# A change to a kernel

A Trainium2 kernel in Tile for eight cores. Each change is traced through the code before it is run; then its result is given, and at the end why.

## The inputs

From the reference program:

~~~python
D_MODEL = 2048
BATCH = 1
SEQ = 256
DEPTH = 1
DEC_BATCH = 1
DEC_SEQ = 512
PAST_LEN = 128
H_A = 8
DK_A = 128
DV_A = 128
W_A = H_A * DV_A
CONV_DIM = 2 * H_A * DK_A + H_A * DV_A
KCONV = 5
CHUNK = 64
H_B = 8
Q_LORA = 1536
KV_LORA = 512
D_NOPE = 128
D_ROPE = 64
DV_B = 128
W_B = H_B * DV_B
Q_BLOCK = 128
ROPE_THETA = 10000.0
EPS = 1e-6
IN_SPLITS = (CONV_DIM, W_A, H_A, H_A, H_A, H_A, Q_LORA, KV_LORA, D_ROPE, W_B, D_MODEL, D_MODEL)
N_IN = sum(IN_SPLITS)
kernel_name = 'hybrid_gdn_mla_gated_encoder'
_drawn_inputs = setup_float32
def setup_float32(seed: int = 0) -> dict:
    key = jax.random.key(0)
    ks = jax.random.split(key, 24)
    nrm = lambda k, shape, fan: jax.random.normal(k, shape, jnp.float32) * (fan ** -0.5)
    gain = lambda k, shape: 1.0 + 0.02 * jax.random.normal(k, shape, jnp.float32)
    def dt_bias(k):
        dt = jnp.exp(jax.random.uniform(k, (DEPTH, H_A), jnp.float32) * (math.log(0.1) - math.log(0.001)) + math.log(0.001))
        return dt + jnp.log(-jnp.expm1(-dt))
    def a_log(k):
        return jnp.log(jax.random.uniform(k, (DEPTH, H_A), jnp.float32, 1.0, 16.0))
    return {
        'x_prompt': jax.random.normal(ks[0], (BATCH, SEQ, D_MODEL), jnp.float32),
        'x_sample': jax.random.normal(ks[1], (DEC_BATCH, DEC_SEQ, D_MODEL), jnp.float32),
        'norm_in': gain(ks[2], (DEPTH, D_MODEL)),
        'w_in': nrm(ks[3], (DEPTH, D_MODEL, N_IN), D_MODEL),
        'conv_w': nrm(ks[4], (DEPTH, KCONV, CONV_DIM), KCONV),
        'a_log_f': a_log(ks[5]),
        'dt_bias_f': dt_bias(ks[6]),
        'a_log_b': a_log(ks[7]),
        'dt_bias_b': dt_bias(ks[8]),
        'o_norm_a': gain(ks[9], (DEPTH, DV_A)),
        'q_a_norm': gain(ks[10], (DEPTH, Q_LORA)),
        'w_q_b': nrm(ks[11], (DEPTH, Q_LORA, H_B * (D_NOPE + D_ROPE)), Q_LORA),
        'kv_a_norm': gain(ks[12], (DEPTH, KV_LORA)),
        'w_kv_b': nrm(ks[13], (DEPTH, KV_LORA, H_B * (D_NOPE + DV_B)), KV_LORA),
        'w_pa': nrm(ks[14], (DEPTH, W_A, D_MODEL), W_A),
        'w_pb': nrm(ks[15], (DEPTH, W_B, D_MODEL), W_B),
        'w_out': nrm(ks[16], (DEPTH, D_MODEL, D_MODEL), D_MODEL),
        'norm_f': gain(ks[17], (D_MODEL,)),
    }
def setup_float32(seed=0):
    import zlib
    import numpy as np
    out = dict(_drawn_inputs(seed))
    spreads = {}
    factors = {'norm_in': 5.514, 'o_norm_a': 28.193, 'q_a_norm': 8.0, 'kv_a_norm': 8.0, 'norm_f': 7.974}
    for name, (base, spread) in spreads.items():
        noise = np.random.default_rng([zlib.crc32(name.encode()), seed]).standard_normal(out[name].shape)
        drawn = base * np.exp(spread * noise) if base else spread * noise
        out[name] = __import__('jax').numpy.asarray(drawn.astype(out[name].dtype))
    for name, factor in factors.items():
        out[name] = (out[name] * factor).astype(out[name].dtype)
    return out
def setup_inputs():
    return {k: jnp.asarray(v).astype(jnp.bfloat16) for k, v in setup_float32(0).items()}
~~~

## The kernel

This version passes the check below.

~~~python
from contextlib import ExitStack
import ml_dtypes
import numpy as np
from concourse import bass, mybir
from concourse.libnrt import PhysicalAddress, get_dma_mask_from_physical, logical_to_physical_core_id
BF = mybir.dt.bfloat16
F32 = mybir.dt.float32
AF = mybir.ActivationFunctionType
ALU = mybir.AluOpType
AX = mybir.AxisListType.X
ET = mybir.EngineType
GROUP = [list(range(8))]
EPS = 1e-6
NT = 6
ALL = ("core_a", "core_b", "hbm")
SEGS = ((0, 256), (256, 512))
def input_shard_spec():
    return {
        "w_q_b": (None, None, ALL),
        "w_kv_b": (None, None, ALL),
        "w_pa": (None, None, ALL),
        "w_pb": (None, None, ALL),
        "w_out": (None, None, ALL),
        "a_log_f": (None, ALL),
        "a_log_b": (None, ALL),
        "dt_bias_f": (None, ALL),
        "dt_bias_b": (None, ALL),
        "norm_f": (ALL,),
    }
def _consts():
    i = np.arange(128)
    tri = np.stack([(i[:, None] <= i[None, :]), (i[:, None] >= i[None, :])]).astype(np.float32)
    lv = []
    for b in (1, 2, 4, 8, 16, 32, 64):
        j, c = i[:, None], i[None, :]
        same = (j // (2 * b)) == (c // (2 * b))
        f = same & ((j // b) % 2 == 0) & ((c // b) % 2 == 1)
        lv.append(np.stack([f, f.T]))
    lv = np.stack(lv).astype(np.float32)
    pos = np.concatenate([np.arange(256), np.arange(512)]).astype(np.float32)
    inv = (10000.0 ** (-np.arange(0, 64, 2, dtype=np.float32) / 64)).astype(np.float32)
    ang = pos[:, None] * inv[None, :]
    cs = np.stack([np.cos(ang), np.sin(ang)]).astype(np.float32)
    cs = cs.reshape(2, 6, 128, 32).transpose(2, 0, 1, 3).copy()
    return tri, lv, cs
def kernel(tc, ins, outs):
    nc = tc.nc
    with ExitStack() as es:
        pid = nc.partition_id()
        R = es.enter_context(tc.sbuf_pool(name="R", bufs=1))
        C = es.enter_context(tc.sbuf_pool(name="c", bufs=1))
        W = es.enter_context(tc.sbuf_pool(name="wk", bufs=1))
        RO = es.enter_context(tc.sbuf_pool(name="rot", bufs=2))
        PS = es.enter_context(tc.psum_pool(name="ps", bufs=3))
        es.enter_context(tc.manual_schedule(engines={ET.PE, ET.Activation, ET.DVE, ET.SP}))
        _body(tc, nc, ins, outs, pid, R, C, W, RO, PS)
def _body(tc, nc, ins, outs, pid, R, C, W, RO, PS):
    bf = ml_dtypes.bfloat16
    tri_np, lv_np, cs_np = _consts()
    cb = np.concatenate([np.eye(128, dtype=np.float32), lv_np.transpose(2, 0, 1, 3).reshape(128, 14 * 128),
                         tri_np.transpose(1, 0, 2).reshape(128, 256),
                         (tri_np.transpose(1, 0, 2).reshape(128, 256) - 1) * 30000], axis=1)
    cb_d = nc.inline_tensor(cb.astype(bf))
    cf_d = nc.inline_tensor(np.concatenate([tri_np.transpose(1, 0, 2).reshape(128, 256), cs_np.reshape(128, 384)], axis=1).copy())
    w_in = ins["w_in"][0]
    V, S, G, T, SY = nc.vector, nc.scalar, nc.gpsimd, nc.tensor, nc.sync
    K = 1024
    def psum(tag, shape, dt=F32, bufs=3):
        return PS.tile(shape, dt, tag=tag, name=tag, bufs=bufs)
    zer = C.tile([128, 512], BF, name="zer")
    G.memset(zer[:], 0.0)
    xs = R.tile([96, 2048], BF, offset=68 * K, name="xs")
    SY.dma_start(out=xs[0:32, :], in_=ins["x_prompt"][0, bass.ds(pid * 32, 32), :])
    SY.dma_start(out=xs[32:96, :], in_=ins["x_sample"][0, bass.ds(pid * 64, 64), :])
    cbt = C.tile([128, 128 + 1792 + 512], BF, name="cbt")
    SY.dma_start(out=cbt[:, 0:128], in_=cb_d[:, 0:128])
    ginb = C.tile([128, 16], BF, name="ginb")
    SY.dma_start(out=ginb[:], in_=ins["norm_in"].rearrange("o (k p) -> p (o k)", p=128))
    ident = cbt[:, 0:128]
    lv = cbt[:, 128:1920].rearrange("p (l d c) -> p l d c", l=7, d=2)
    trib = cbt[:, 1920:2176].rearrange("p (d c) -> p d c", d=2)
    mneg = cbt[:, 2176:2432].rearrange("p (d c) -> p d c", d=2)
    gin = C.tile([128, 16], F32, name="gin")
    def load_w(slot, off, cols=128):
        wt = R.tile([128, 16, cols], BF, offset=(24 + 4 * slot) * K, name=f"w{off}")
        SY.dma_start(out=wt[:], in_=w_in[:, bass.ds(pid * cols + off, cols)].rearrange("(k p) c -> p k c", p=128))
        return wt
    O_A, O_Q, O_R, O_GA, O_GB, O_MA, O_MB = 4096, 4128, 6176, 3072, 6240, 7264, 9312
    wk = load_w(0, 1024)
    ones = C.tile([128, 128], BF, name="ones")
    G.memset(ones[:], 1.0)
    onesf = C.tile([128, 128], F32, name="onesf")
    G.memset(onesf[:], 1.0)
    pidg = nc.gpsimd.partition_id()
    raws = []
    for s in range(3):
        rw = [R.tile([128, n + 4], BF, offset=108 * K + s * 1600 + sg * 544, name=f"raw{s}{sg}") for sg, (_, n) in enumerate(SEGS)]
        for sg, (_, n) in enumerate(SEGS):
            G.memset(rw[sg][:, 0:2], 0.0)
            G.memset(rw[sg][:, n + 2:n + 4], 0.0)
        raws.append(rw)
    xg = [R.tile([128, 8, 4, 96], BF, offset=6 * K * j, name=f"xg{j}") for j in range(4)]
    ss = C.tile([96, 2], F32, name="ss")
    rs = C.tile([96, 1], F32, name="rs")
    def xn(sg, k):
        return xg[k // 4][:, :, k % 4, 0:32] if sg == 0 else xg[k // 4][:, :, k % 4, 32:96]
    mhalf = C.tile([128, 16], F32, name="mhalf")
    G.memset(mhalf[:], -0.5)
    def rsqrt(out, in_, bias):
        if bias:
            G.tensor_scalar(out=out, in0=in_, scalar1=bias, scalar2=1.0, op0=ALU.add, op1=ALU.mult)
            in_ = out
        n = int(np.prod(out.shape[1:]))
        mh = mhalf[0:out.shape[0], 0:n]
        if len(out.shape) == 3:
            mh = mh.rearrange("p (a b) -> p a b", a=out.shape[1])
        G.tensor_tensor(out=out, in0=in_, in1=mh, op=ALU.pow)
    R2048 = float(np.sqrt(2048.0))
    warm = C.tile([128, 1], F32, name="warm")
    S.activation(out=warm[:], in_=zer[:, 0:1], func=AF.Exp)
    junk = [R.tile([96, 1024], BF, offset=(60 + 2 * j) * K, name=f"junk{j}") for j in range(2)]
    S.activation(out=junk[0][:], in_=xs[:, 0:1024], func=AF.Square, scale=1.0 / R2048, accum_out=ss[:, 0:1])
    V.tensor_tensor_reduce(out=junk[1][:], in0=xs[:, 1024:2048], in1=xs[:, 1024:2048], scale=1.0 / 2048, scalar=0.0,
                           op0=ALU.mult, op1=ALU.add, accum_out=ss[:, 1:2])
    V.scalar_tensor_tensor(out=rs[:], in0=ss[:, 0:1], scalar=EPS, in1=ss[:, 1:2], op0=ALU.add, op1=ALU.add)
    rsqrt(rs[:], rs[:], 0.0)
    V.tensor_copy(out=gin[:], in_=ginb[:])
    xsend = [R.tile([128, 4, 96], BF, offset=64 * K + 768 * j, name=f"xsend{j}") for j in range(4)]
    with tc.collective(replica_groups=GROUP, shared_outs=[x[:] for x in xg], sems=4) as cc:
        def xscale(j):
            V.tensor_scalar(out=xs[:, j * 512:(j + 1) * 512], in0=xs[:, j * 512:(j + 1) * 512], scalar1=rs[:], scalar2=None, op0=ALU.mult)
        pts = {}
        def xtr(j):
            pts[j] = psum("gd", [128, 4, 96], BF)
            for kk in range(4):
                T.transpose(pts[j][:, kk, :], xs[:, (4 * j + kk) * 128:(4 * j + kk + 1) * 128], ident[0:96, 0:96])
        xscale(0)
        xscale(1)
        xtr(0)
        for j in range(4):
            if j < 3:
                xtr(j + 1)
            pt = pts[j]
            for kk in range(2):
                k = 4 * j + kk
                S.activation(out=xsend[j][:, kk, :], in_=pt[:, kk, :], func=AF.Copy, scale=gin[:, k:k + 1])
            V.tensor_tensor(out=xsend[j][:, 2:4, :], in0=pt[:, 2:4, :],
                            in1=gin[:, 4 * j + 2:4 * j + 4].unsqueeze(2).broadcast_to((128, 2, 96)), op=ALU.mult)
            if j < 2:
                xscale(j + 2)
            if j == 3:
                gate = R.tile([128, 2], BF, offset=28 * K, name="gate")
                V.tensor_copy(out=gate[:], in_=xsend[3][:, 2, 0:2])
            inc = cc.remote_dma_broadcast_einops(xg[j][:].rearrange("p r k t -> p r (k t)"), xsend[j][:].rearrange("p k t -> p (k t)"),
                                                 remote_sem=cc.sems[j], repeat="R p f -> S p R f")
            cc.wait_inc(cc.sems[j], inc, acquire=[xg[j][:]])
    wq_a = R.tile([128, 16, 128], BF, offset=28 * K, name="wq_a")
    for h in range(2):
        SY.dma_start(out=wq_a[:, 8 * h:8 * h + 8, :],
                     in_=w_in[h * 1024:h * 1024 + 1024, bass.ds(pid * 128, 128)].rearrange("(k p) c -> p k c", p=128))
    cw = C.tile([128, 3, 5], BF, name="cw")
    cwf = C.tile([128, 3, 5], F32, name="cwf")
    for s in (1, 0, 2):
        SY.dma_start(out=cw[:, s, :], in_=ins["conv_w"][0][:, bass.ds(pid * 128 + s * 1024, 128)].rearrange("k c -> c k"))
    wabr = C.tile([128, 16, 96], BF, name="wabr")
    SY.dma_start(out=wabr[:, :, 0:64], in_=w_in[:, O_R:O_R + 64].rearrange("(k p) c -> p k c", p=128))
    SY.dma_start(out=wabr[:, :, 64:96], in_=w_in[:, O_A:O_A + 32].rearrange("(k p) c -> p k c", p=128))
    wv = load_w(2, 2048)
    wlat = load_w(3, O_Q, 256)
    SY.dma_start(out=cbt[:, 128:], in_=cb_d[:, 128:])
    cft = C.tile([128, 640], F32, name="cft")
    SY.dma_start(out=cft[:], in_=cf_d[:, :])
    tri = cft[:, 0:256].rearrange("p (d c) -> p d c", d=2)
    cs = cft[:, 256:640].rearrange("p (a t c) -> p a t c", a=2, t=NT)
    hp = C.tile([128, 4], F32, name="hp")
    hpb = C.tile([128, 4], BF, name="hpb")
    for n, k in enumerate(("a_log_f", "a_log_b", "dt_bias_f", "dt_bias_b")):
        SY.dma_start(out=hpb[:, n:n + 1], in_=ins[k].broadcast_to((128, 1)))
    onab = C.tile([128, 1], BF, name="onab")
    SY.dma_start(out=onab[:], in_=ins["o_norm_a"].rearrange("o p -> p o"))
    lgain = C.tile([128, 16], BF, name="lgain")
    SY.dma_start(out=lgain[:, 0:12], in_=ins["q_a_norm"].rearrange("o (k p) -> p (o k)", p=128))
    SY.dma_start(out=lgain[:, 12:16], in_=ins["kv_a_norm"].rearrange("o (k p) -> p (o k)", p=128))
    lg2 = C.tile([128, 2], F32, name="lg2")
    def project(wt, evac, c0=0, segs=(0, 1)):
        for sg in segs:
            n = SEGS[sg][1]
            pp = psum("acc", [128, n])
            for k in range(16):
                T.matmul(pp[:], lhsT=wt[:, k, c0:c0 + 128], rhs=xn(sg, k), start=(k == 0), stop=(k == 15))
                if k % 4 == 3:
                    if k == 15:
                        evac(pp, sg)
                    yield 4 * n / 1950.0
    def run(gen):
        for _ in gen:
            pass
    chan = [W.tile([128, 768], BF, name=f"ch{s}") for s in range(3)]
    caccs = {}
    def ev_conv(s):
        def ev(pp, sg):
            t0, n = SEGS[sg]
            raw = raws[s][sg]
            S.activation(out=raw[:, 2:n + 2], in_=pp[:], func=AF.Copy)
            if sg == 0:
                caccs[s] = R.tile([128, 768], F32, offset=(105 if s == 0 else 102) * K, name=f"cacc{s}")
            acc = caccs[s]
            V.tensor_scalar(out=acc[:, t0:t0 + n], in0=raw[:, 0:n], scalar1=cwf[:, s, 0:1], scalar2=None, op0=ALU.mult)
            for k in range(1, 5):
                V.scalar_tensor_tensor(out=acc[:, t0:t0 + n], in0=raw[:, k:k + n], scalar=cwf[:, s, k:k + 1],
                                       in1=acc[:, t0:t0 + n], op0=ALU.mult, op1=ALU.add)
        return ev
    def silu(s):
        acc = caccs[s]
        th = RO.tile([128, 768], BF, name="th", bufs=1)
        S.activation(out=th[:], in_=acc[:], func=AF.Tanh, scale=0.5)
        V.scalar_tensor_tensor(out=chan[s][:], in0=th[:], scalar=1.0, in1=acc[:], op0=ALU.add, op1=ALU.mult)
    ktok = W.tile([128, NT, 128], BF, name="ktok")
    qtok = W.tile([128, NT, 128], BF, name="qtok")
    vtok = W.tile([128, NT, 128], BF, name="vtok")
    kT = W.tile([128, 768], BF, name="kT")
    qT = W.tile([128, 768], BF, name="qT")
    def l2_a(s):
        sq = RO.tile([128, 768], BF, name="sq")
        V.tensor_tensor(out=sq[:], in0=chan[s][:], in1=chan[s][:], op=ALU.mult)
        return sq
    def l2_b(s, sq):
        pp = psum("gd", [128, NT])
        for t in range(NT):
            T.matmul(pp[:, t:t + 1], lhsT=sq[:, t * 128:(t + 1) * 128], rhs=ones[:, 0:1], start=True, stop=True)
        nss = W.tile([128, NT], F32, name=f"nss{s}")
        nrs = W.tile([128, NT], F32, name=f"nrs{s}")
        m = 128.0 if s == 0 else 1.0
        V.tensor_scalar(out=nss[:], in0=pp[:], scalar1=m, scalar2=4 * EPS * m, op0=ALU.mult, op1=ALU.add)
        rsqrt(nrs[:], nss[:], 0.0)
        pt = psum("gd", [128, NT, 128], BF)
        for t in range(NT):
            T.transpose(pt[:, t, :], chan[s][:, t * 128:(t + 1) * 128], ident)
        return pt, nrs
    def l2_c(s, pt, nrs):
        V.tensor_tensor(out=(qtok, ktok)[s][:], in0=pt[:], in1=nrs[:].unsqueeze(2).broadcast_to((128, NT, 128)), op=ALU.mult)
    def l2_d(s):
        src, dst = (qtok, ktok)[s], (qT, kT)[s]
        pt = psum("gd", [128, 768], BF)
        for t in range(NT):
            T.transpose(pt[:, t * 128:(t + 1) * 128], src[:, t, :], ident)
        S.activation(out=dst[:], in_=pt[:], func=AF.Copy)
    acc4 = {sg: psum("acc", [128, n]) for sg, (_, n) in enumerate(SEGS)}
    V.tensor_copy(out=cwf[:], in_=cw[:])
    for j in range(4):
        for sg in range(2):
            for k in range(4 * j, 4 * j + 4):
                T.matmul(acc4[sg][:], lhsT=wk[:, k, :], rhs=xn(sg, k), start=(k == 0), stop=(k == 15))
            if j == 3:
                ev_conv(1)(acc4[sg], sg)
    LW = 2 * 768 + 24
    lat_t = {}
    sg_t = [W.tile([128, 768], BF, name=f"sg{i}") for i in range(2)]
    gm = [W.tile([128, 768], BF, name=f"gm{m}") for m in range(4)]
    tail = {}
    def allgather(dst, src, pat="R p f -> S p R f"):
        with tc.collective(replica_groups=GROUP, shared_outs=[dst], sems=1) as cc:
            (recv,) = cc.sems
            inc = cc.remote_dma_broadcast_einops(dst, src, remote_sem=recv, repeat=pat)
            cc.wait_inc(recv, inc, acquire=[dst])
    def f_lat():
        lsendf = R.tile([128, LW // 2], F32, offset=96 * K, name="lsend")
        lsend = lsendf[:].bitcast(BF)
        sqs = [RO.tile([128, 768], BF, name="sq") for m in range(2)]
        for m in range(2):
            def ev(pp, sg, m=m):
                t0, n = SEGS[sg]
                V.tensor_scalar(out=lsend[:, m * 768 + t0:m * 768 + t0 + n], in0=pp[:], scalar1=lg2[:, m:m + 1], scalar2=None, op0=ALU.mult)
                S.activation(out=sqs[m][:, t0:t0 + n], in_=pp[:], func=AF.Square)
            yield from project(wlat, ev, c0=m * 128)
        yield 0.5
        st = psum("acc", [128, NT, 2])
        for t in range(NT):
            for m in range(2):
                T.matmul(st[:, t, m:m + 1], lhsT=sqs[m][:, t * 128:(t + 1) * 128], rhs=ones[:, 0:1], start=True, stop=True)
        V.tensor_copy(out=lsendf[:, 768:LW // 2], in_=st[:].rearrange("p t m -> p (t m)"))
        latgf = R.tile([128, 8, LW // 2], F32, offset=56 * K, name="latg")
        allgather(latgf[:], lsendf[:])
        lat_t["f"] = latgf
        yield 0.4
    wgm = []
    def f_gates():
        wgm.append(load_w(2, O_MB, 256))
        for i, wt in enumerate((wga, wgb)):
            def ev(pp, sg, i=i):
                t0, n = SEGS[sg]
                th = RO.tile([128, 512], BF, name="thg")
                S.activation(out=th[:, 0:n], in_=pp[:], func=AF.Tanh, scale=0.5)
                V.scalar_tensor_tensor(out=sg_t[i][:, t0:t0 + n], in0=th[:, 0:n], scalar=1.0, in1=pp[:], op0=ALU.add, op1=ALU.mult)
            yield from project(wt, ev)
            if i == 0:
                V.tensor_scalar(out=sg_t[0][:], in0=sg_t[0][:], scalar1=ona[:], scalar2=None, op0=ALU.mult)
    def f_gm():
        wgm.append(load_w(0, O_MA, 256))
        for m in range(4):
            def ev(pp, sg, m=m):
                t0, n = SEGS[sg]
                S.activation(out=gm[m][:, t0:t0 + n], in_=pp[:], func=AF.Tanh, scale=0.5)
                V.tensor_scalar(out=gm[m][:, t0:t0 + n], in0=gm[m][:, t0:t0 + n], scalar1=0.5, scalar2=0.5, op0=ALU.mult, op1=ALU.add)
            yield from project(wgm[m // 2], ev, c0=(m % 2) * 128)
    att = {}
    def att_head():
        latgf = lat_t["f"]
        latg = latgf[:].rearrange("p r f -> p (r f)").bitcast(BF).rearrange("p (r f) -> p r f", r=8)
        lst = latgf[:, :, 768:LW // 2]
        lss = W.tile([128, 2, NT], F32, name="lss")
        l2 = W.tile([128, 2, 12], F32, name="l2")
        V.tensor_reduce(out=l2[:, 0, :], in_=lst[:, 0:6, :].rearrange("p r f -> p f r"), axis=AX, op=ALU.add)
        V.tensor_reduce(out=l2[:, 1, :], in_=lst[:, 6:8, :].rearrange("p r f -> p f r"), axis=AX, op=ALU.add)
        V.tensor_reduce(out=lss[:].rearrange("p a t -> p (a t)"), in_=l2[:].rearrange("p a (t m) -> p (a t) m", m=2), axis=AX, op=ALU.add)
        lrs = W.tile([128, 2, NT], F32, name="lrs")
        V.tensor_scalar(out=lss[:, 0, :], in0=lss[:, 0, :], scalar1=1.0 / 1536, scalar2=None, op0=ALU.mult)
        V.tensor_scalar(out=lss[:, 1, :], in0=lss[:, 1, :], scalar1=1.0 / 512, scalar2=None, op0=ALU.mult)
        rsqrt(lrs[:], lss[:], EPS)
        att["lrs"], att["latg"] = lrs, latg
    def f_proj():
        lrs, latg = att["lrs"], att["latg"]
        def lat(j, t):
            return latg[:, j // 2, (j % 2) * 768 + t * 128:(j % 2) * 768 + (t + 1) * 128]
        qt = R.tile([128, NT, 256], BF, offset=87 * K, name="qt")
        kt = R.tile([128, NT, 256], BF, offset=90 * K, name="kt")
        vt = R.tile([128, NT, 128], BF, offset=93 * K, name="vt")
        G.memset(qt[:, :, 192:256], 0.0)
        G.memset(kt[:, :, 192:256], 0.0)
        qpe = R.tile([128, NT, 64], F32, offset=96768, name="qpe")
        for t in range(NT):
            pk = psum("acc", [128, 256])
            for j in range(4):
                T.matmul(pk[:], lhsT=lat(12 + j, t), rhs=wkv[:, j, :], start=(j == 0), stop=(j == 3))
            S.activation(out=kt[:, t, 0:128], in_=pk[:, 0:128], func=AF.Copy, scale=lrs[:, 1, t:t + 1])
            V.tensor_scalar(out=vt[:, t, :], in0=pk[:, 128:256], scalar1=lrs[:, 1, t:t + 1], scalar2=None, op0=ALU.mult)
            yield 0.55
            pq = psum("acc", [128, 192])
            for j in range(12):
                T.matmul(pq[:], lhsT=lat(j, t), rhs=wq[:, j, :], start=(j == 0), stop=(j == 11))
                if j == 5:
                    yield 0.6
            S.activation(out=qt[:, t, 0:128], in_=pq[:, 0:128], func=AF.Copy, scale=lrs[:, 0, t:t + 1])
            V.tensor_scalar(out=qpe[:, t, :], in0=pq[:, 128:192], scalar1=lrs[:, 0, t:t + 1], scalar2=None, op0=ALU.mult)
            yield 0.6
        wp = {}
        for nm in ("w_pb", "w_pa"):
            wp[nm] = R.tile([128, 8, 256], BF, offset=(56 + 4 * len(wp)) * K, name=nm)
            SY.dma_start(out=wp[nm][:], in_=ins[nm][0].rearrange("(k p) c -> p k c", p=128))
        wo = R.tile([128, 16, 256], BF, offset=64 * K, name="wo")
        SY.dma_start(out=wo[:], in_=ins["w_out"][0].rearrange("(k p) c -> p k c", p=128))
        gf = W.tile([128, 256], BF, name="gf")
        SY.dma_start(out=gf[:], in_=ins["norm_f"].rearrange("(o c) -> o c", o=1).broadcast_to((128, 256)))
        tail.update(wp=wp, wo=wo, gf=gf)
        yield 0.01
        for src, dst in ((abr[:, :, 0:64], kt), (qpe, qt)):
            t1, t2 = src[:, :, 0:32], src[:, :, 32:64]
            a = RO.tile([128, NT, 32], F32, name="ra", bufs=1)
            b = RO.tile([128, NT, 32], F32, name="rb", bufs=1)
            G.tensor_tensor(out=a[:], in0=t1, in1=cs[:, 0], op=ALU.mult)
            G.tensor_tensor(out=b[:], in0=t2, in1=cs[:, 1], op=ALU.mult)
            G.tensor_tensor(out=dst[:, :, 128:160], in0=a[:], in1=b[:], op=ALU.subtract)
            a2 = RO.tile([128, NT, 32], F32, name="ra2", bufs=1)
            b2 = RO.tile([128, NT, 32], F32, name="rb2", bufs=1)
            e2 = G if dst is kt else V
            e2.tensor_tensor(out=a2[:], in0=t1, in1=cs[:, 1], op=ALU.mult)
            e2.tensor_tensor(out=b2[:], in0=t2, in1=cs[:, 0], op=ALU.mult)
            e2.tensor_tensor(out=dst[:, :, 160:192], in0=a2[:], in1=b2[:], op=ALU.add)
        tr = {}
        for n, (nm, src, c0) in enumerate((("k", kt, 0), ("kp", kt, 128), ("q", qt, 0), ("qp", qt, 128))):
            pt = psum("acc", [128, 768], BF)
            for t in range(NT):
                T.transpose(pt[:, t * 128:(t + 1) * 128], src[:, t, c0:c0 + 128], ident)
            dst = R.tile([128, 768], BF, offset=96 * K + 1536 * n, name=f"T{nm}")
            if n % 2 == 0:
                V.tensor_copy(out=dst[:], in_=pt[:])
            else:
                S.activation(out=dst[:], in_=pt[:], func=AF.Copy)
            tr[nm] = dst
            yield 0.45
        att.update(tr=tr, vt=vt)
    def f_soft():
        tr, vt = att["tr"], att["vt"]
        ob = W.tile([128, 768], BF, name="ob")
        sc = float(192 ** -0.5)
        st = {}
        def scores(t):
            k0, nk = (0, 2) if t < 2 else (2, 4)
            ksl = slice(k0 * 128, (k0 + nk) * 128)
            qsl = slice(t * 128, (t + 1) * 128)
            pp = psum("acc", [128, nk * 128])
            T.matmul(pp[:], lhsT=tr["q"][:, qsl], rhs=tr["k"][:, ksl], start=True, stop=False)
            T.matmul(pp[:], lhsT=tr["qp"][:, qsl], rhs=tr["kp"][:, ksl], start=False, stop=True)
            mx = RO.tile([128, 1], F32, name="mx")
            V.reduce_max(out=mx[:], in_=pp[:], axis=AX)
            V.tensor_scalar(out=mx[:], in0=mx[:], scalar1=-sc, scalar2=None, op0=ALU.mult)
            pb = RO.tile([128, 512], BF, name="pb")
            sm = RO.tile([128, 1], F32, name="sm")
            S.activation(out=pb[:, 0:nk * 128], in_=pp[:], func=AF.Exp, scale=sc, bias=mx[:], accum_out=sm[:])
            V.reciprocal(out=sm[:], in_=sm[:])
            V.tensor_scalar(out=pb[:, 0:nk * 128], in0=pb[:, 0:nk * 128], scalar1=sm[:], scalar2=None, op0=ALU.mult)
            st[t] = (k0, nk, pb)
        def ptrans(t):
            k0, nk, pb = st[t]
            pt = psum("acc", [128, nk * 128], BF)
            for k in range(nk):
                T.transpose(pt[:, k * 128:(k + 1) * 128], pb[:, k * 128:(k + 1) * 128], ident)
            pT = RO.tile([128, 512], BF, name="pT")
            S.activation(out=pT[:, 0:nk * 128], in_=pt[:], func=AF.Copy)
            st[t] = (k0, nk, pT)
        def pv(t):
            k0, nk, pT = st[t]
            qsl = slice(t * 128, (t + 1) * 128)
            po = psum("acc", [128, 128])
            for k in range(nk):
                T.matmul(po[:], lhsT=vt[:, k0 + k, :], rhs=pT[:, k * 128:(k + 1) * 128], start=(k == 0), stop=(k == nk - 1))
            V.scalar_tensor_tensor(out=ob[:, qsl], in0=po[:], scalar=0.5, in1=sg_t[1][:, qsl], op0=ALU.mult, op1=ALU.mult)
        for i in range(NT + 2):
            if i < NT:
                scores(i)
                yield 0.5
            if 0 <= i - 1 < NT:
                ptrans(i - 1)
                yield 0.3
            if 0 <= i - 2 < NT:
                pv(i - 2)
                yield 0.3
        obg = R.tile([128, 8, 768], BF, offset=80 * K + 512, name="obg")
        allgather(obg[:], ob[:])
        tail["obg"] = obg
    def f_mix(a, m, ratio):
        debt = 0.0
        for c in a:
            yield c
            debt += c * ratio
            while debt > 0:
                c = next(m, None)
                if c is None:
                    break
                debt -= c
                yield c
    def chain():
        yield from f_lat()
        yield from f_gates()
        att_head()
        g = f_gm()
        for _ in range(3):
            yield next(g)
        yield from f_mix(f_proj(), g, 0.15)
        yield from f_mix(f_soft(), g, 1.5)
        yield from g
    filler = chain()
    fstate = [0.0]
    def fill(us):
        fstate[0] += us
        while fstate[0] > 0:
            c = next(filler, None)
            if c is None:
                fstate[0] = 0.0
                return
            fstate[0] -= c
    wga = load_w(0, O_GA)
    def stepped(gen, at):
        for i, _ in enumerate(gen):
            if i in at:
                at[i]()
    sq, nt = {}, {}
    def silu_sq(s):
        silu(s)
        sq[s] = l2_a(s)
    asend = R.tile([96, 100], F32, offset=72 * K, name="asend")
    G.memset(asend[:, 64:68], 0.0)
    def abr_own():
        pp = psum("acc", [96, 96])
        for k in range(16):
            T.matmul(pp[:], lhsT=xsend[k // 4][:, k % 4, :], rhs=wabr[:, k, :], start=(k == 0), stop=(k == 15))
        S.activation(out=asend[:, 0:64], in_=pp[:, 0:64], func=AF.Copy)
        S.activation(out=asend[:, 68:100], in_=pp[:, 64:96], func=AF.Copy)
    stepped(project(wq_a, ev_conv(0)), {5: lambda: silu_sq(1), 6: abr_own})
    araw = R.tile([96, 8, 100], F32, offset=73 * K, name="araw")
    allgather(araw[:], asend[:])
    G.tensor_copy(out=araw[:, :, 64:68], in_=araw[:, :, 68:100].rearrange("p r (f h) -> p r f h", f=4)[:, :, :, bass.ds(pidg, 1)].rearrange("p r f o -> p r (f o)"))
    abr = W.tile([128, NT, 68], F32, name="abr")
    for a in range(4):
        SY.dma_start(out=abr[32 * a:32 * a + 32, 0:2, :], in_=araw[0:32, a:8:4, 0:68])
    for a in range(2):
        SY.dma_start(out=abr[64 * a:64 * a + 64, 2:6, :], in_=araw[32:96, a:8:2, 0:68])
    stepped(project(wv, ev_conv(2)), {4: lambda: nt.update(k=l2_b(1, sq[1])), 5: lambda: l2_c(1, *nt["k"]),
                                      6: lambda: silu_sq(0)})
    wgb = load_w(1, O_GB)
    V.tensor_copy(out=lg2[:], in_=lgain[:, bass.ds(pid * 2, 2)])
    wq = R.tile([128, 12, 192], BF, offset=80 * K + 512, name="wq")
    SY.dma_start(out=wq[:], in_=ins["w_q_b"][0].rearrange("(k p) c -> p k c", p=128))
    wkv = R.tile([128, 4, 256], BF, offset=85 * K, name="wkv")
    SY.dma_start(out=wkv[:], in_=ins["w_kv_b"][0].rearrange("(k p) c -> p k c", p=128))
    V.tensor_copy(out=hp[:], in_=hpb[:])
    ona = C.tile([128, 1], F32, name="ona")
    V.tensor_scalar(out=ona[:], in0=onab[:], scalar1=0.5, scalar2=None, op0=ALU.mult)
    beta = W.tile([128, 2, NT], F32, name="beta")
    S.activation(out=beta[:], in_=abr[:, :, 66:68].rearrange("p t d -> p d t"), func=AF.Tanh, scale=0.5)
    V.tensor_scalar(out=beta[:], in0=beta[:], scalar1=0.5, scalar2=0.5, op0=ALU.mult, op1=ALU.add)
    xgt = W.tile([128, 2, NT], F32, name="xgt")
    sp = W.tile([128, 2, NT], F32, name="sp")
    for d in range(2):
        V.tensor_scalar(out=xgt[:, d, :], in0=abr[:, :, 64 + d], scalar1=hp[:, 2 + d:3 + d], scalar2=None, op0=ALU.add)
    nal = W.tile([128, 2], F32, name="nal")
    S.activation(out=nal[:], in_=hp[:, 0:2], func=AF.Exp)
    S.activation(out=sp[:], in_=xgt[:], func=AF.Abs)
    S.activation(out=sp[:], in_=sp[:], func=AF.Exp, scale=-1.0)
    S.activation(out=sp[:], in_=sp[:], func=AF.Ln, bias=1.0)
    fill(1.0)
    nt["q"] = l2_b(0, sq[0])
    l2_d(1)
    fill(1.0)
    l2_c(0, *nt["q"])
    V.scalar_tensor_tensor(out=xgt[:], in0=xgt[:], scalar=0.0, in1=sp[:], op0=ALU.max, op1=ALU.add)
    g = W.tile([128, 2, NT], F32, name="g")
    for d in range(2):
        V.tensor_scalar(out=g[:, d, :], in0=xgt[:, d, :], scalar1=nal[:, d:d + 1], scalar2=-1.0, op0=ALU.mult, op1=ALU.mult)
    ghb = W.tile([128, 2, NT], BF, name="ghb")
    glb = W.tile([128, 2, NT], BF, name="glb")
    V.tensor_copy(out=ghb[:], in_=g[:])
    V.tensor_tensor(out=glb[:], in0=g[:], in1=ghb[:], op=ALU.subtract)
    silu(2)
    fill(1.5)
    pc = psum("gd", [128, 24])
    for d in range(2):
        T.matmul(pc[:, d * 6:d * 6 + 6], lhsT=tri[:, d, :], rhs=g[:, d, :], start=True, stop=True)
    T.matmul(pc[:, 12:24], lhsT=onesf[:], rhs=g[:].rearrange("p d t -> p (d t)"), start=True, stop=True)
    gc = W.tile([128, 24], F32, name="gc")
    V.tensor_copy(out=gc[:], in_=pc[:])
    egc = W.tile([128, 24], F32, name="egc")
    S.activation(out=egc[:], in_=gc[:], func=AF.Exp)
    kd = W.tile([128, 12], F32, name="kd")
    V.tensor_tensor(out=kd[:], in0=gc[:, 12:24], in1=gc[:, 0:12], op=ALU.subtract)
    S.activation(out=kd[:], in_=kd[:], func=AF.Exp)
    fill(1.0)
    l2_d(0)
    fill(1.0)
    pt = psum("gd", [128, 768], BF)
    for t in range(NT):
        T.transpose(pt[:, t * 128:(t + 1) * 128], chan[2][:, t * 128:(t + 1) * 128], ident)
    S.activation(out=vtok[:].rearrange("p t c -> p (t c)"), in_=pt[:], func=AF.Copy, scale=0.5)
    pgs = [psum("ot", [128, 2, 128], bufs=2), psum("ot", [128, 4, 128], bufs=2)]
    TP = ((0, 2), (2, 4))
    for (t0, n), pg in zip(TP, pgs):
        for u in range(n):
            sl = slice((t0 + u) * 128, (t0 + u + 1) * 128)
            T.matmul(pg[:, u, :], lhsT=kT[:, sl], rhs=kT[:, sl], start=True, stop=True)
    E, qe, AT, aT, ke, kdec = {}, {}, {}, {}, {}, {}
    for d in range(2):
        E[d] = R.tile([128, 6, 128], BF, offset=44 * K + 1536 * d, name=f"E{d}")
        AT[d] = R.tile([128, 6, 128], BF, offset=47 * K + 1536 * d, name=f"AT{d}")
        aT[d] = R.tile([128, 6, 128], BF, offset=50 * K + 1536 * d, name=f"aT{d}")
        ke[d] = R.tile([128, 6, 128], BF, offset=53 * K + 1536 * d, name=f"ke{d}")
        qe[d] = R.tile([128, 6, 128], BF, offset=123 * K + 1536 * d, name=f"qe{d}")
        kdec[d] = R.tile([128, 6, 128], BF, offset=126 * K + 1536 * d, name=f"kdec{d}")
        dif = RO.tile([128, 6, 128], F32, name="dif", bufs=1)
        er = RO.tile([128, 6, 128], BF, name="er", bufs=1)
        for h in range(2):
            pr = psum("gd", [128, 3, 128])
            for u in range(3):
                for n, gg in enumerate((ghb, glb)):
                    T.matmul(pr[:, u, :], lhsT=gg[:, d, h * 3 + u:h * 3 + u + 1].broadcast_to((128, 128)), rhs=trib[:, d, :], start=(n == 0), stop=(n == 1))
            for u in range(3):
                t = h * 3 + u
                V.scalar_tensor_tensor(out=dif[:, t, :], in0=pr[:, u, :], scalar=gc[:, d * 6 + t:d * 6 + t + 1], in1=mneg[:, d, :],
                                       op0=ALU.subtract, op1=ALU.add)
            S.activation(out=er[:, h * 3:h * 3 + 3, :], in_=pr[:], func=AF.Exp)
            fill(1.0)
        S.activation(out=E[d][:], in_=dif[:], func=AF.Exp)
        (V, G)[d].tensor_tensor(out=AT[d][:], in0=E[d][:], in1=beta[:, d, :].unsqueeze(2).broadcast_to((128, 6, 128)), op=ALU.mult)
        G.tensor_tensor(out=qe[d][:].rearrange("p t c -> p (t c)"), in0=er[:].rearrange("p t c -> p (t c)"), in1=qT[:], op=ALU.mult)
    def masked(l, d, eng):
        bt = RO.tile([128, 6, 128], BF, name=f"bt{d}")
        eng.tensor_tensor(out=bt[:], in0=AT[d][:], in1=lv[:, l, d, :].unsqueeze(1).broadcast_to((128, 6, 128)), op=ALU.mult)
        return bt
    def half(ap, b, par):
        return ap.rearrange("p t (n two b) -> p t n two b", two=2, b=b)[:, :, :, par, :]
    U, Tm = {}, {}
    for d in range(2):
        for (t0, n), pg in zip(TP, pgs):
            V.tensor_tensor(out=AT[d][:, t0:t0 + n, :], in0=pg[:], in1=AT[d][:, t0:t0 + n, :], op=ALU.mult)
        bt = masked(0, d, V)
        U[d] = R.tile([128, 6, 128], BF, offset=114 * K + 1536 * d, name=f"U{d}")
        V.tensor_tensor(out=U[d][:], in0=ident.unsqueeze(1).broadcast_to((128, 6, 128)), in1=bt[:], op=ALU.subtract)
        fill(1.5)
        pt = psum("gd", [128, 6, 128], BF)
        for u in range(6):
            T.transpose(pt[:, u, :], U[d][:, u, :], ident)
        Tm[d] = R.tile([128, 6, 128], BF, offset=117 * K + 1536 * d, name=f"Tm{d}")
        S.activation(out=Tm[d][:], in_=pt[:], func=AF.Copy)
    bts = {(1, d): masked(1, d, (V, G)[d]) for d in range(2)}
    for t0, n in TP:
        pq = psum("gd", [128, n, 128])
        for u in range(n):
            sl = slice((t0 + u) * 128, (t0 + u + 1) * 128)
            T.matmul(pq[:, u, :], lhsT=kT[:, sl], rhs=qT[:, sl], start=True, stop=True)
        for d in range(2):
            V.tensor_tensor(out=aT[d][:, t0:t0 + n, :], in0=pq[:], in1=E[d][:, t0:t0 + n, :], op=ALU.mult)
    fill(2.0)
    for l in range(1, 7):
        b = 2 ** l
        X = {}
        for d in range(2):
            ev, od = (0, 1) if d == 0 else (1, 0)
            X[d] = RO.tile([128, 6, 128], BF, name=f"X{d}")
            G.memset(half(X[d][:], b, od), 0.0)
            px = psum("gd", [128, 6, 64])
            for u in range(6):
                T.matmul(px[:, u, :], lhsT=bts[l, d][:, u, :], rhs=half(Tm[d][:], b, ev)[:, u], start=True, stop=True)
            S.activation(out=half(X[d][:], b, ev), in_=px[:].rearrange("p t (n b) -> p t n b", b=b), func=AF.Copy)
            if l < 6:
                bts[l + 1, d] = masked(l + 1, d, (V, G)[d])
        if l < 5:
            dst, col = ((ke, egc), (kdec, kd))[(l - 1) // 2]
            d = (l - 1) % 2
            for t in range(NT):
                S.activation(out=dst[d][:, t, :], in_=ktok[:, t, :], func=AF.Copy, scale=col[:, d * 6 + t:d * 6 + t + 1])
        fill(1.2)
        if l < 6:
            for d in range(2):
                ev, od = (0, 1) if d == 0 else (1, 0)
                pw = psum("gd", [128, 6, 64])
                for u in range(6):
                    T.matmul(pw[:, u, :], lhsT=U[d][:, u, :], rhs=half(X[d][:], b, ev)[:, u], start=True, stop=True)
                V.tensor_tensor(out=half(Tm[d][:], b, ev), in0=half(Tm[d][:], b, ev), in1=pw[:].rearrange("p t (n b) -> p t n b", b=b), op=ALU.subtract)
        for d in range(2):
            ev, od = (0, 1) if d == 0 else (1, 0)
            pu = psum("gd", [128, 6, 64])
            for u in range(6):
                T.matmul(pu[:, u, :], lhsT=X[d][:, u, :], rhs=half(U[d][:], b, od)[:, u], start=True, stop=True)
            V.tensor_tensor(out=half(U[d][:], b, od), in0=half(U[d][:], b, od), in1=pu[:].rearrange("p t (n b) -> p t n b", b=b), op=ALU.subtract)
        fill(1.2)
    nwT = {}
    for d in range(2):
        nwT[d] = R.tile([128, 6, 128], BF, offset=120 * K + 1536 * d, name=f"nwT{d}")
        for h in range(2):
            pw = psum("gd", [128, 3, 128])
            for u in range(3):
                T.matmul(pw[:, u, :], lhsT=ke[d][:, h * 3 + u, :], rhs=U[d][:, h * 3 + u, :], start=True, stop=True)
            S.activation(out=nwT[d][:, h * 3:h * 3 + 3, :], in_=pw[:], func=AF.Copy, scale=-1.0)
        fill(0.5)
    oa = W.tile([128, 768], BF, name="oa")
    oP = [psum("ot", [128, 2, 128], bufs=2), psum("ot", [128, 4, 128], bufs=2)]
    for sg, (_, n) in enumerate(SEGS):
        T.matmul(oP[sg][:].rearrange("p t c -> p (t c)"), lhsT=zer[:, 0:128], rhs=zer[:, 0:n], start=True, stop=False)
    chains = [(0, 0, [0, 1]), (0, 1, [1, 0]), (1, 0, [2, 3, 4, 5]), (1, 1, [5, 4, 3, 2])]
    state = {}
    oss = W.tile([128, NT], F32, name="oss")
    ors = W.tile([128, NT], F32, name="ors")
    R128 = float(np.sqrt(128.0))
    def o_norm1(sg):
        t0, n = SEGS[sg]
        for t in range(t0 // 128, (t0 + n) // 128):
            junk = RO.tile([128, 128], BF, name="junko")
            S.activation(out=junk[:], in_=oP[sg][:, t - t0 // 128, :], func=AF.Square, scale=1.0 / R128, accum_out=oss[:, t:t + 1])
        c = slice(t0 // 128, (t0 + n) // 128)
        rsqrt(ors[:, c], oss[:, c], EPS)
        on = R.tile([128, n], BF, offset=102 * K + 1536 * sg, name=f"on{sg}")
        V.tensor_tensor(out=on[:].rearrange("p (t c) -> p t c", c=128), in0=oP[sg][:],
                        in1=ors[:, c].unsqueeze(2).broadcast_to((128, n // 128, 128)), op=ALU.mult)
        return on
    def o_norm2(sg, on):
        t0, n = SEGS[sg]
        pp = psum("gd", [128, n], BF)
        for u in range(n // 128):
            T.transpose(pp[:, u * 128:(u + 1) * 128], on[:, u * 128:(u + 1) * 128], ident)
        V.tensor_tensor(out=oa[:, t0:t0 + n], in0=pp[:], in1=sg_t[0][:, t0:t0 + n], op=ALU.mult)
    for step in range(4):
        act = [(ci,) + c for ci, c in enumerate(chains) if step < len(c[2])]
        vns = {}
        for ci, sg, d, tiles in act:
            t = tiles[step]
            Sb = state.get(ci)
            pv = psum("gd", [128, 128])
            T.matmul(pv[:], lhsT=U[d][:, t, :], rhs=vtok[:, t, :], start=True, stop=Sb is None)
            if Sb is not None:
                T.matmul(pv[:], lhsT=nwT[d][:, t, :], rhs=Sb[:], start=False, stop=True)
            vn = RO.tile([128, 128], BF, name=f"vn{ci}")
            S.activation(out=vn[:], in_=pv[:], func=AF.Copy, scale=beta[:, d, t:t + 1])
            vns[ci] = vn
        fill(0.6)
        for ci, sg, d, tiles in act:
            t = tiles[step]
            td = d * 6 + t
            Sb = state.get(ci)
            if step + 1 < len(tiles):
                pS = psum("gd", [128, 128])
                T.matmul(pS[:], lhsT=kdec[d][:, t, :], rhs=vns[ci][:], start=True, stop=True)
                Sn = RO.tile([128, 128], BF, name=f"S{ci}")
                if Sb is None:
                    V.tensor_copy(out=Sn[:], in_=pS[:])
                else:
                    V.scalar_tensor_tensor(out=Sn[:], in0=Sb[:], scalar=egc[:, 12 + td:13 + td], in1=pS[:], op0=ALU.mult, op1=ALU.add)
                state[ci] = Sn
            oo = oP[sg][:, t - 2 * sg, :]
            last = step + 1 == len(tiles)
            T.matmul(oo, lhsT=aT[d][:, t, :], rhs=vns[ci][:], start=False, stop=False)
            if Sb is not None:
                T.matmul(oo, lhsT=qe[d][:, t, :], rhs=Sb[:], start=False, stop=last and d == 1)
        fill(0.6)
        if step == 1:
            onp = o_norm1(0)
        if step == 2:
            o_norm2(0, onp)
    ons = o_norm1(1)
    fill(3.5)
    o_norm2(1, ons)
    oag = R.tile([128, 8, 768], BF, offset=44 * K, name="oag")
    allgather(oag[:], oa[:])
    fill(1000.0)
    obg, wp, wo, gf = tail["obg"], tail["wp"], tail["wo"], tail["gf"]
    def final(i):
        fss = W.tile([128, 2], F32, name=f"fss{i}")
        V.tensor_reduce(out=fss[:], in_=fins[i][:, :, :, 128].rearrange("p r t -> p t r"), axis=AX, op=ALU.add)
        V.tensor_tensor(out=fss[:], in0=fss[:], in1=pays[i][:, :, 128], op=ALU.add)
        V.tensor_scalar(out=fss[:], in0=fss[:], scalar1=1.0 / 2048, scalar2=None, op0=ALU.mult)
        rsqrt(fss[:], fss[:], EPS)
        finb = fins[i][:].rearrange("p r t c -> p (r t c)").bitcast(BF).rearrange("p (r t c) -> p r t c", r=7, t=2)
        payb = pays[i][:].rearrange("p t c -> p (t c)").bitcast(BF).rearrange("p (t c) -> p t c", t=2)
        for u in range(2):
            t = 2 * i + u
            yo = R.tile([128, 8, 256], BF, offset=(44 + 4 * (t % 3)) * K, name=f"yo{t}")
            if u == 0:
                V.tensor_scalar(out=yo[:, 0, :], in0=payb[:, u, 0:256], scalar1=fss[:, u:u + 1], scalar2=None, op0=ALU.mult)
                V.tensor_scalar(out=yo[:, 1:8, :], in0=finb[:, :, u, 0:256], scalar1=fss[:, u:u + 1], scalar2=None, op0=ALU.mult)
            else:
                S.activation(out=yo[:, 0, :], in_=payb[:, u, 0:256], func=AF.Copy, scale=fss[:, u:u + 1])
                S.activation(out=yo[:, 1:8, :], in_=finb[:, :, u, 0:256], func=AF.Copy, scale=fss[:, u:u + 1])
            dst = outs[0][0, t * 128:(t + 1) * 128, :] if t < 2 else outs[1][0, (t - 2) * 128:(t - 1) * 128, :]
            SY.dma_start(out=dst, in_=yo[:].rearrange("p r c -> p (r c)"))
    mb = R.tile([128, 2, 768], BF, offset=29 * K, name="mb")
    for m in range(2):
        for (t0, n) in SEGS:
            pp = psum("acc", [128, n])
            for k in range(8):
                T.matmul(pp[:], lhsT=wp["w_pb"][:, k, m * 128:(m + 1) * 128], rhs=obg[:, k, t0:t0 + n], start=(k == 0), stop=(k == 7))
            V.tensor_tensor(out=mb[:, m, t0:t0 + n], in0=pp[:], in1=gm[m][:, t0:t0 + n], op=ALU.mult)
    xr = R.tile([128, NT, 256], BF, offset=32 * K, name="xr")
    SY.dma_start(out=xr[:, 0:2, :], in_=ins["x_prompt"][0, :, bass.ds(pid * 256, 256)].rearrange("(t p) c -> p t c", p=128))
    SY.dma_start(out=xr[:, 2:6, :], in_=ins["x_sample"][0, :, bass.ds(pid * 256, 256)].rearrange("(t p) c -> p t c", p=128))
    mgs, fins, pays = [], [], {}
    for i in range(3):
        mgs.append(R.tile([128, 8, 512], BF, offset=(103 + 8 * i) * K, name=f"mg{i}"))
        fins.append(R.tile([128, 7, 2, 129], F32, offset=i * 7232, name=f"fin{i}"))
        G.memset(fins[i][:], 0.0)
    with tc.collective(replica_groups=GROUP, shared_outs=[x[:] for x in mgs + fins], sems=6) as cc:
        for i in range(3):
            sl = slice(i * 256, (i + 1) * 256)
            ms = R.tile([128, 2, 256], BF, offset=26 * K + 1024 * i, name=f"ms{i}")
            for m in range(2):
                pp = psum("acc", [128, 256])
                for k in range(8):
                    T.matmul(pp[:], lhsT=wp["w_pa"][:, k, m * 128:(m + 1) * 128], rhs=oag[:, k, sl], start=(k == 0), stop=(k == 7))
                tm = R.tile([128, 256], F32, offset=(95 + m) * K, name=f"tm{i}{m}")
                V.tensor_tensor(out=tm[:], in0=pp[:], in1=gm[2 + m][:, sl], op=ALU.mult)
                V.tensor_tensor(out=ms[:, m, :], in0=tm[:], in1=mb[:, m, sl], op=ALU.add)
            inc = cc.remote_dma_broadcast_einops(mgs[i][:], ms[:].rearrange("p m t -> p (m t)"), remote_sem=cc.sems[i], repeat="R p f -> S p R f")
            cc.wait_inc(cc.sems[i], inc, acquire=[mgs[i][:]])
        for i in range(3):
            pay = pays[i] = R.tile([128, 2, 129], F32, offset=97 * K + 1056 * i, name=f"pay{i}")
            payb = pay[:].rearrange("p t c -> p (t c)").bitcast(BF).rearrange("p (t c) -> p t c", t=2)
            for u in range(2):
                t = 2 * i + u
                pp = psum("acc", [128, 256])
                for j in range(16):
                    c0 = (j % 2) * 256 + u * 128
                    T.matmul(pp[:], lhsT=mgs[i][:, j // 2, c0:c0 + 128], rhs=wo[:, j, :], start=(j == 0), stop=(j == 15))
                y = R.tile([128, 256], F32, offset=(93 + t % 2) * K, name=f"y{t}")
                V.tensor_tensor(out=y[:], in0=pp[:], in1=xr[:, t, :], op=ALU.add)
                V.tensor_tensor(out=payb[:, u, 0:256], in0=y[:], in1=gf[:], op=ALU.mult)
                junk2 = R.tile([128, 256], BF, offset=101 * K, name=f"junk2{t}")
                S.activation(out=junk2[:], in_=y[:], func=AF.Square, accum_out=pay[:, u, 128:129])
            for arm in tc.SwitchCoreId([ET.Pool], n=128):
                rank = arm.logical % 8
                base = arm.logical - rank
                dst = PhysicalAddress.from_phys(logical_to_physical_core_id(base, arm.node_id_4))
                if rank == 0:
                    phys = [logical_to_physical_core_id(base + r, arm.node_id_4) for r in range(1, 8)]
                    n = sum(get_dma_mask_from_physical(p, dst.phys).bit_count() for p in phys)
                    cc.wait_inc(cc.sems[3 + i], n, acquire=[fins[i][:]])
                else:
                    cc.remote_dma(fins[i][:, rank - 1], pay[:], remote_sem=cc.sems[3 + i], pid=dst.pnc, routing_id=dst.rid,
                                  dma_engine_mask=get_dma_mask_from_physical(arm.pa.phys, dst.phys))
            if i > 0:
                final(i - 1)
        final(2)
~~~

## The check

Each version is built for the chip and then run in the instruction-level simulator with its race detector on. The run must end, and the outputs must be finite and agree with the reference within bounds. A version can fail by a data race, a semaphore race, a deadlock, NaN or inf, wrong values, a read of memory that it has not written, or a refusal by the build. The simulator fills memory that was never written with NaN and refuses most reads of bytes that still belong to an earlier tile. Tile gives a tile its slot at its first write; tiles of one tag take their slots in the order in which the code first writes them, while other ready work may be reordered; a deadlock over slots is found when the kernel is built.

## Change 1, to the kernel above

~~~diff
--- before.py
+++ after.py
@@ -485,10 +485,11 @@
         SY.dma_start(out=abr[32 * a:32 * a + 32, 0:2, :], in_=araw[0:32, a:8:4, 0:68])
     for a in range(2):
         SY.dma_start(out=abr[64 * a:64 * a + 64, 2:6, :], in_=araw[32:96, a:8:2, 0:68])
-    stepped(project(wv, ev_conv(2)), {4: lambda: nt.update(k=l2_b(1, sq[1])), 5: lambda: l2_c(1, *nt["k"]),
-                                      6: lambda: silu_sq(0)})
+    stepped(project(wv, ev_conv(2)), {6: lambda: nt.update(k=l2_b(1, sq[1])), 7: lambda: silu_sq(0)})
+    V.tensor_copy(out=lg2[:], in_=lgain[:, bass.ds(pid * 2, 2)])
+    fill(1.6)
+    l2_c(1, *nt["k"])
     wgb = load_w(1, O_GB)
-    V.tensor_copy(out=lg2[:], in_=lgain[:, bass.ds(pid * 2, 2)])
     wq = R.tile([128, 12, 192], BF, offset=80 * K + 512, name="wq")
     SY.dma_start(out=wq[:], in_=ins["w_q_b"][0].rearrange("(k p) c -> p k c", p=128))
     wkv = R.tile([128, 4, 256], BF, offset=85 * K, name="wkv")
@@ -496,6 +497,9 @@
     V.tensor_copy(out=hp[:], in_=hpb[:])
     ona = C.tile([128, 1], F32, name="ona")
     V.tensor_scalar(out=ona[:], in0=onab[:], scalar1=0.5, scalar2=None, op0=ALU.mult)
+    fill(3.5)
+    nt["q"] = l2_b(0, sq[0])
+    l2_d(1)
     beta = W.tile([128, 2, NT], F32, name="beta")
     S.activation(out=beta[:], in_=abr[:, :, 66:68].rearrange("p t d -> p d t"), func=AF.Tanh, scale=0.5)
     V.tensor_scalar(out=beta[:], in0=beta[:], scalar1=0.5, scalar2=0.5, op0=ALU.mult, op1=ALU.add)
@@ -508,10 +512,7 @@
     S.activation(out=sp[:], in_=xgt[:], func=AF.Abs)
     S.activation(out=sp[:], in_=sp[:], func=AF.Exp, scale=-1.0)
     S.activation(out=sp[:], in_=sp[:], func=AF.Ln, bias=1.0)
-    fill(1.0)
-    nt["q"] = l2_b(0, sq[0])
-    l2_d(1)
-    fill(1.0)
+    fill(3.0)
     l2_c(0, *nt["q"])
     V.scalar_tensor_tensor(out=xgt[:], in0=xgt[:], scalar=0.0, in1=sp[:], op0=ALU.max, op1=ALU.add)
     g = W.tile([128, 2, NT], F32, name="g")
@@ -522,7 +523,7 @@
     V.tensor_copy(out=ghb[:], in_=g[:])
     V.tensor_tensor(out=glb[:], in0=g[:], in1=ghb[:], op=ALU.subtract)
     silu(2)
-    fill(1.5)
+    fill(3.0)
     pc = psum("gd", [128, 24])
     for d in range(2):
         T.matmul(pc[:, d * 6:d * 6 + 6], lhsT=tri[:, d, :], rhs=g[:, d, :], start=True, stop=True)
@@ -584,7 +585,7 @@
         bt = masked(0, d, V)
         U[d] = R.tile([128, 6, 128], BF, offset=114 * K + 1536 * d, name=f"U{d}")
         V.tensor_tensor(out=U[d][:], in0=ident.unsqueeze(1).broadcast_to((128, 6, 128)), in1=bt[:], op=ALU.subtract)
-        fill(1.5)
+        fill(3.4)
         pt = psum("gd", [128, 6, 128], BF)
         for u in range(6):
             T.transpose(pt[:, u, :], U[d][:, u, :], ident)
@@ -627,11 +628,12 @@
                 V.tensor_tensor(out=half(Tm[d][:], b, ev), in0=half(Tm[d][:], b, ev), in1=pw[:].rearrange("p t (n b) -> p t n b", b=b), op=ALU.subtract)
         for d in range(2):
             ev, od = (0, 1) if d == 0 else (1, 0)
-            pu = psum("gd", [128, 6, 64])
+            pu = psum("ot", [128, 6, 64], bufs=2)
             for u in range(6):
                 T.matmul(pu[:, u, :], lhsT=X[d][:, u, :], rhs=half(U[d][:], b, od)[:, u], start=True, stop=True)
             V.tensor_tensor(out=half(U[d][:], b, od), in0=half(U[d][:], b, od), in1=pu[:].rearrange("p t (n b) -> p t n b", b=b), op=ALU.subtract)
         fill(1.2)
+    fill(1.5)
     nwT = {}
     for d in range(2):
         nwT[d] = R.tile([128, 6, 128], BF, offset=120 * K + 1536 * d, name=f"nwT{d}")
@@ -657,6 +659,9 @@
             S.activation(out=junk[:], in_=oP[sg][:, t - t0 // 128, :], func=AF.Square, scale=1.0 / R128, accum_out=oss[:, t:t + 1])
         c = slice(t0 // 128, (t0 + n) // 128)
         rsqrt(ors[:, c], oss[:, c], EPS)
+    def o_norm1b(sg):
+        t0, n = SEGS[sg]
+        c = slice(t0 // 128, (t0 + n) // 128)
         on = R.tile([128, n], BF, offset=102 * K + 1536 * sg, name=f"on{sg}")
         V.tensor_tensor(out=on[:].rearrange("p (t c) -> p t c", c=128), in0=oP[sg][:],
                         in1=ors[:, c].unsqueeze(2).broadcast_to((128, n // 128, 128)), op=ALU.mult)
@@ -680,7 +685,7 @@
             vn = RO.tile([128, 128], BF, name=f"vn{ci}")
             S.activation(out=vn[:], in_=pv[:], func=AF.Copy, scale=beta[:, d, t:t + 1])
             vns[ci] = vn
-        fill(0.6)
+        fill(0.9)
         for ci, sg, d, tiles in act:
             t = tiles[step]
             td = d * 6 + t
@@ -699,13 +704,15 @@
             T.matmul(oo, lhsT=aT[d][:, t, :], rhs=vns[ci][:], start=False, stop=False)
             if Sb is not None:
                 T.matmul(oo, lhsT=qe[d][:, t, :], rhs=Sb[:], start=False, stop=last and d == 1)
-        fill(0.6)
+        fill(0.9)
         if step == 1:
-            onp = o_norm1(0)
+            o_norm1(0)
         if step == 2:
-            o_norm2(0, onp)
-    ons = o_norm1(1)
-    fill(3.5)
+            o_norm2(0, o_norm1b(0))
+    o_norm1(1)
+    fill(2.8)
+    ons = o_norm1b(1)
+    fill(1.5)
     o_norm2(1, ons)
     oag = R.tile([128, 8, 768], BF, offset=44 * K, name="oag")
     allgather(oag[:], oa[:])
~~~

### Trace

**Step 1. Hunks.**
- H1: in `project(wv, ...)` `l2_b(1)` moves from index 4 to 6, `silu_sq(0)` from 6 to 7; `l2_c(1)` leaves the dict. The `lg2` copy moves up; a new `fill(1.6)` precedes `l2_c(1)` and `wgb`. Touches tag "gd", tag "sq", `lg2`, filler.
- H2: `fill(3.5)`, `l2_b(0)`, `l2_d(1)` now stand before `beta`.
- H3: those calls go from after `sp`; `fill(3.0)` stays.
- H4, H5: larger fills (3.0, 3.4).
- H6: `pu` moves from "gd" to "ot" (bufs=2); extra `fill(1.5)`.
- H7 to H9: `o_norm1` splits; `o_norm1b` builds `on`; fills 0.9, 2.8, 1.5.

**Step 2. Do indices 6 and 7 exist?** `project` loops 2 segments and yields at k=3,7,11,15, so eight yields, i = 0..7. At i=7 `evac` has already run, since it precedes the yield. `nt["k"]` is set at i=6 and read after `stepped` returns. `silu_sq(0)` reads `caccs[0]` at 105K, filled by `project(wq_a, ev_conv(0))`. `ev_conv(2)` writes 102K to 105K, whose former tenant `cacc1` was read by `silu(1)` at index 5 of the wq_a project. All names are bound.

**Step 3. What does the earliest filler need?** `fill(1.6)` is now the first fill, and it starts `f_lat`. Its costs are 4·256/1950 = 0.525 and 4·512/1950 = 1.05. From 1.6: 1.075, 0.55, 0.025, -0.5, so four yields; the fourth runs the evacuation of m=0, sg=0. That evacuation reads `lg2[:, m:m+1]`. The diff puts `V.tensor_copy(out=lg2[:], ...)` directly above `fill(1.6)`, so the scale is written first, on the same engine and tracked by Tile. `lgain` came from two DMAs much earlier. `wlat` is loaded before as well. `lsend` lies at 98304..101424, below `cacc` at 104448.

**Step 4. Can the "sq" slots deadlock?** The tag has two slots and is first written as `sq[1]`, `sq[0]`, `sqs[0]`, `sqs[1]`. `sqs[0]` is written in `fill(1.6)` and needs the slot of `sq[1]`, whose last readers are the matmuls of `l2_b(1)` at index 6, earlier on PE. `sqs[1]` needs `sq[0]` released by `l2_b(0)`, which now follows `fill(3.5)`. State -0.5 + 3.5 = 3.0; at 1.05 each: 1.95, 0.9, -0.15. Three yields, all in m=0, sg=1, with the last quarter outstanding. So `sqs[1]` is not written yet when `l2_b(0)` is issued. Then `fill(3.0)`: 2.85, 1.8 (sg=1 evacuated), 1.275, 0.75, 0.225, -0.3; the last of these evacuates m=1, sg=0 and first writes `sqs[1]`, after `l2_b(0)`. The margin was one segment (4 quarters plus one), and it holds.

**Step 5. "gd" pressure around the moved l2 calls.** After `l2_b(1)`: `pp` is freed by the `nss` op, `pt` lives until `l2_c(1)`. The filler only asks for "acc". `l2_b(0)` then takes `pp` and `pt`; `l2_d(1)` takes one more and reads `ktok`, which `l2_c(1)` wrote above. At most three are alive, and `pp` and the `l2_d` tile free without help from any later PE instruction. `l2_c(0)` comes before `pc`. No slot waits on something behind it.

**Step 6. `beta` after `l2_d(1)`.** ACT now issues the `kT` copy before the `beta` tanh, which waits for the `abr` DMAs. The `kT` copy depends on PE and DVE work that does not need `abr`. No cycle.

**Step 7. Filler further along.** Sums: 1.6+3.5+3.0+3.0 = 11.1; with two more 1.0 fills 13.1; four in the E loop 17.1; 2·3.4 gives 23.9; `fill(2.0)` 25.9. `f_lat` ends near 13.5, so `f_gates` starts inside the E loop, with `wgb` and `ona` bound long before. `load_w(2, O_MB, 256)` lands on 32K..40K over `wv` and `wlat`, whose matmuls are all earlier in the code. `att_head` comes near 26.1, in l=1, instead of a late l. Its `latg` spans 57344..82304, ending below `wq` at 82432; `araw` and `asend` there were read before. Does DVE stall there on a send behind it? What the send needs from DVE, the evacuations into `lsend` and last the `st` copy, is issued earlier on DVE in every core, so no.

**Step 8. `f_proj` inside the inverse loop.** `qt`, `kt`, `vt`, `qpe` occupy 87K..96K, T tiles 96K..102K, `wp` and `wo` 56K..72K. The GDN tiles sit at 44K..56K and 114K..129K, and `on` at 102K upward: T ends at 96K+6144 = 104448, exactly where `on0` begins. The ranges are disjoint. `wp` overlays `latg` only after the last `lat(...)` read in the code. "acc" has at most the paused `pq` and the paused gm `pp` alive, leaving a third.

**Step 9. `pu` in "ot".** `pu` is 6·64·4 = 1536 bytes, within one bank; the other tiles of the tag are 1024 and 2048. First writes: pgs0, pgs1, then `pu` twelve times, then oP0, oP1, alternating over two slots. Is `pgs` still needed when l=1, d=0 writes `pu`? Its last reads are the `AT[d]` products on DVE in the `U` loop, ahead of the l loop. l=1, d=1 likewise takes pgs1's slot. A middle trip, l=3: `pu` d=0 needs l=2's d=0 tile, read by the `U` subtract already issued. At l=6 both are read before `oP` is written. Nothing accumulates into `pu` (`start=True, stop=True`). `oP` then opens with a `start=True` zero matmul, which by the Trainium skill's PSUM page clears the written bits of the whole bank for those quadrants, so bits left by `pu` do not leak into `start=False` sums.

**Step 10. The o_norm split.** `o_norm1` retains `oss`, `ors`; `o_norm1b` recomputes `c`, makes `on` and reaches `return on`. For sg=0 the chains have two tiles, so `oP[0]` is complete at step 1; its read at step 2 sees the same bank, since no later "ot" tile is requested. `ors[:, 0:2]` is written by Pool before DVE reads it. For sg=1 `o_norm1(1)` follows step 3. `cacc2` at 102K was last read by `silu(2)`. `sg_t[0]` is needed by `o_norm2(0)`, with the filler past 26.1: written.

**Step 11. Collective order.** The filler total before the `oag` gather is about 54.3; `obg` comes near 58, still in `fill(1000.0)`. Were it to come earlier, every core runs the same order and `obg` shares no bytes with `oag`.

**Step 12. Weighing.** No fault follows. The riskiest new access is the earlier filler start, with `lg2` read and the "sq" slots taken before `l2_b(0)`; it is closed by the moved `lg2` copy and by `fill(3.5)` stopping in m=0, sg=1. The forecast is a pass.

Verdict before the run: it passes the check (chance of passing: 88 in 100).

### Result

The version passed the check.

## Why change 1 passed

A near version read memory that it had not written, or went out of bounds:

~~~text
concourse.bass_interp.WorkerFailure: Worker process crashed during simulation: 1 (exit code 1), 2 (exit code 1), 3 (exit code 1), 4 (exit code 1), 5 (exit code 1), 6 (exit code 1), 7 (exit code 1), 8 (exit code 1)
Worker 1 raised RuntimeError: Attempt to read data for sbuf tensor lg2_255 (id: 46) accessed memory that's uninitialized
(The other workers' errors are in this exception's `raised`, and on stderr.)
~~~

From that version to this one:

~~~diff
--- before.py
+++ after.py
@@ -487,8 +487,8 @@
         SY.dma_start(out=abr[64 * a:64 * a + 64, 2:6, :], in_=araw[32:96, a:8:2, 0:68])
     stepped(project(wv, ev_conv(2)), {6: lambda: nt.update(k=l2_b(1, sq[1])), 7: lambda: silu_sq(0)})
+    V.tensor_copy(out=lg2[:], in_=lgain[:, bass.ds(pid * 2, 2)])
     fill(1.6)
     l2_c(1, *nt["k"])
     wgb = load_w(1, O_GB)
-    V.tensor_copy(out=lg2[:], in_=lgain[:, bass.ds(pid * 2, 2)])
     wq = R.tile([128, 12, 192], BF, offset=80 * K + 512, name="wq")
     SY.dma_start(out=wq[:], in_=ins["w_q_b"][0].rearrange("(k p) c -> p k c", p=128))
~~~

The tightest place is the filler's new first call. `fill(1.6)` starts `f_lat`: a 256-column segment costs 4·256/1950 ≈ 0.525 per yield, so the state runs 1.075, 0.55, 0.025, -0.5. The fourth yield runs the evacuation of m=0, sg=0, which reads `lg2[:, m:m+1]`. The only write of that tile is `V.tensor_copy(out=lg2[:], in_=lgain[:, bass.ds(pid * 2, 2)])`, and here it stands directly above `fill(1.6)`.

The near version had that copy below `wgb = load_w(1, O_GB)`, after the fill. Its message names `lg2_255` as an sbuf tensor read while uninitialized; the copy's place is the only difference between the two versions. In the kernel before the change the copy also came first, because the first filler call was a `fill(1.0)` far below it.

The deciding rule comes from the message together with the code: a read traced before a tile's only write finds memory that this tile has not written: never written at all, as here, or bytes that still belong to an earlier tile. Tile's tracking orders conflicting accesses to a tile as they are written; it does not move a later write ahead of an earlier read of the same bytes.

The later fills keep the "sq" slots sound: `fill(3.5)` ends in m=0, sg=1, before `sqs[1]` is written, and `l2_b(0, sq[0])` follows it. No run shows that slot order broken.

On a chip. No chip run of this version is shown, and a pass in the simulator leaves that open.

The trace in hindsight. The forecast was right. Step 3 decided it: four yields from 1.6 reach the `lg2` read, and the copy above the fill covers it. Its arithmetic recounts exactly, as do the fill states in step 4 and the twelve `pu` tiles in step 9.

Step 11 is false in one number: "`obg` comes near 58". The chain costs 26.1 through the gates, 1.6 for three gate yields, 12.3 plus 2.6 for the projection mix, and 6.6 plus 10.0 for the softmax mix: about 59.2. It still falls after 54.3, so the conclusion stands. Step 1 is loose where it says of H3 that `fill(3.0)` stays: the diff puts it in place of two `fill(1.0)` calls. The later sums count it correctly.

The pass settles, for the simulator, the doubts about the "ot" sharing of `pu` and about reading `oP[0]` one step later.

To carry over. When filler calls are moved or added ahead of existing set-up lines, count the yields the first call consumes and check that every tile its evacuations read is already written above it.
